# A change to a kernel

A Trainium2 kernel in raw Bass for eight cores. Each change is traced through the code before it is run; then its result is given, and at the end why.

## The inputs

From the reference program:

~~~python
D_MODEL = 2048
BATCH = 16
SEQ = 2048
DEPTH = 2
WIDTH_POOL = D_MODEL // 4
WIDTH_CONV = (3 * D_MODEL) // 8
WIDTH_SGU = D_MODEL - WIDTH_POOL - WIDTH_CONV
POOL_WINDOWS = (2, 4, 8, 16)
N_POOL_GROUPS = len(POOL_WINDOWS)
POOL_GROUP_DIM = WIDTH_POOL // N_POOL_GROUPS
CONV_WIDTH = 31
N_SGU_HEADS = 6
SGU_HEAD_DIM = WIDTH_SGU // N_SGU_HEADS
CHUNK = 128
D_FF = 4 * D_MODEL
IN_WIDTH = WIDTH_POOL + 2 * WIDTH_CONV + 2 * WIDTH_SGU
N_MOD = 6
LN_EPS = 1e-5
ALPHA = (2.0 * DEPTH) ** 0.25
BETA = (8.0 * DEPTH) ** -0.25
MOD_INIT = 0.5
kernel_name = 'hybrid_pool_conv_sgu_deepnorm_block'
def setup_inputs(seed: int = 0) -> dict:
    key = jax.random.key(seed)
    ks = jax.random.split(key, 24)
    f32 = jnp.float32
    nrm = lambda k, shape, s: jax.random.normal(k, shape, f32) * s
    L, D = DEPTH, D_MODEL
    return {
        'x': nrm(ks[0], (BATCH, SEQ, D), 1.0),
        'c': nrm(ks[1], (BATCH, D), 1.0),
        'w_mod': nrm(ks[2], (L, D, N_MOD * D), MOD_INIT * D ** -0.5),
        'b_mod': nrm(ks[3], (L, N_MOD * D), 0.02),
        'w_in': nrm(ks[4], (L, D, IN_WIDTH), D ** -0.5),
        'w_pool': nrm(ks[5], (L, N_POOL_GROUPS, POOL_GROUP_DIM, POOL_GROUP_DIM), POOL_GROUP_DIM ** -0.5),
        'ls_pool': 1.0 + nrm(ks[6], (L, WIDTH_POOL), 0.02),
        'conv_w': nrm(ks[7], (L, CONV_WIDTH, WIDTH_CONV), CONV_WIDTH ** -0.5),
        'conv_b': nrm(ks[8], (L, WIDTH_CONV), 0.02),
        'ln_conv_g': 1.0 + nrm(ks[9], (L, WIDTH_CONV), 0.02),
        'ln_conv_b': nrm(ks[10], (L, WIDTH_CONV), 0.02),
        'w_sgu': nrm(ks[11], (L, N_SGU_HEADS, CHUNK, CHUNK), CHUNK ** -0.5),
        'b_sgu': 1.0 + nrm(ks[12], (L, N_SGU_HEADS, CHUNK), 0.02),
        'ln_sgu_g': 1.0 + nrm(ks[13], (L, WIDTH_SGU), 0.02),
        'ln_sgu_b': nrm(ks[14], (L, WIDTH_SGU), 0.02),
        'w_out': nrm(ks[15], (L, D, D), BETA * D ** -0.5),
        'ln_mix_g': 1.0 + nrm(ks[16], (L, D), 0.02),
        'ln_mix_b': nrm(ks[17], (L, D), 0.02),
        'w_ff1': nrm(ks[18], (L, D, D_FF), D ** -0.5),
        'w_ff2': nrm(ks[19], (L, D_FF, D), BETA * D_FF ** -0.5),
        'ln_ff_g': 1.0 + nrm(ks[20], (L, D), 0.02),
        'ln_ff_b': nrm(ks[21], (L, D), 0.02),
    }
~~~

## The kernel

This version passes the check below. Parts that the changes do not touch are left out, as marked.

~~~python
import numpy as np
import concourse.bass as bass
import concourse.mybir as mybir
from concourse.bass_utils import run_bass_kernel_spmd
from contextlib import ExitStack
F32 = mybir.dt.float32
BF16 = mybir.dt.bfloat16
U8 = mybir.dt.uint8
I32 = mybir.dt.int32
F32R = mybir.dt.float32r
AF = mybir.ActivationFunctionType
ALU = mybir.AluOpType
D = 2048
KC = 16
T = 512
L_ALL = 2
SEQ = 2048
NSLOT = 44
SLOTE = 8192
ALPHA = (2.0 * L_ALL) ** 0.25
EPS = 1e-5
EPSM = EPS / (ALPHA * ALPHA)
NCORES = 8
NGC = 192
NTILE = 8
NR = 6
PHASES = [("M", 0), ("F", 0), ("M", 1), ("F", 1)]
class Sem:
    def __init__(self, h):
        self.h = h
        self.count = 0
class Region:
    _all = {}
    def __init__(self, space, lo, hi, name=""):
        self.space, self.lo, self.hi, self.name = space, lo, hi, name
        self.w = None
        self.r = {}
        self._ov = None
        self._ver = -1
        Region._all.setdefault(space, []).append(self)
    def overlaps(self):
        lst = Region._all[self.space]
        if self._ver != len(lst):
            self._ov = [o for o in lst if o.lo < self.hi and self.lo < o.hi]
            self._ver = len(lst)
        return self._ov
class Eng:
    def __init__(self, h, sem, is_pe=False):
        self.h, self.sem, self.is_pe = h, sem, is_pe
        self.known = {}
class K:
    def __init__(self, nc, es):
        self.nc, self.es = nc, es
        self.eng = {}
        for name, h in (("pe", nc.tensor), ("act", nc.scalar), ("dve", nc.vector),
                        ("pool", nc.gpsimd), ("sp", nc.sync)):
            self.eng[name] = Eng(h, self.newsem("e_" + name), is_pe=(name == "pe"))
    def newsem(self, name):
        return Sem(self.es.enter_context(self.nc.semaphore(name)))
    def _waits(self, E, reads, writes):
        deps = {}
        def add(tk):
            s, v = tk
            if deps.get(s, 0) < v:
                deps[s] = v
# ... lines 66 to 82 left out
    def op(self, eng, fn, reads=(), writes=(), inc=True):
        E = self.eng[eng]
        self._waits(E, reads, writes)
        ins = fn()
        v = E.sem.count + 1
        if inc:
            ins.then_inc(E.sem.h, 1)
            E.sem.count += 1
        for R in reads:
            if R.r.get(E.sem, 0) < v:
                R.r[E.sem] = v
        for R in writes:
            R.w = (E.sem, v)
            R.r = {}
        return ins
    def dma(self, q, out, in_, reads, writes, sem, **kw):
        E = self.eng[q]
        self._waits(E, reads, writes)
        ins = E.h.dma_start(out=out, in_=in_, **kw)
        ins.then_inc(sem.h, 16)
        sem.count += 16
        for R in reads:
            R.r[sem] = sem.count
        for R in writes:
            R.w = (sem, sem.count)
            R.r = {}
        return ins
    def dmas(self, q, pairs, reads, writes, sem):
        E = self.eng[q]
        self._waits(E, reads, writes)
        for out, in_ in pairs:
            E.h.dma_start(out=out, in_=in_).then_inc(sem.h, 16)
            sem.count += 16
        for R in reads:
            R.r[sem] = sem.count
        for R in writes:
            R.w = (sem, sem.count)
            R.r = {}
class Buf:
    def __init__(self, arena_ap, lo, nbytes, name):
        self.a, self.lo, self.nbytes, self.name = arena_ap, lo, nbytes, name
        self.reg = Region("sb", lo, lo + nbytes, name)
        self._subs = {}
    def v(self, dt, lo=0, n=None):
        esz = 4 if dt in (F32, I32, F32R) else (2 if dt == BF16 else 1)
        if n is None:
            n = (self.nbytes - lo) // esz
        return self.a[:, self.lo + lo:self.lo + lo + n * esz].bitcast(dt)
    def sub(self, lo, nbytes):
        key = (lo, nbytes)
        if key not in self._subs:
            self._subs[key] = Region("sb", self.lo + lo, self.lo + lo + nbytes, f"{self.name}[{lo}]")
        return self._subs[key]
NMS = 12
SLOT_COLS = [8192, 8192, 8192, 6144, 6144, 8192, 8192, 4096] + [8192] * 36
MOD_AFTER = {"M": [0, 2, 5, 6], "F": [15, 18, 21, 24]}
def _mod_plan():
    plan = {("M", 0, 0): [8, 9, 10, 11]}
    for t in range(6):
        plan[("M", 0, 2 + t)] = [12 + 2 * t, 13 + 2 * t]
    for t in range(6):
        plan[("F", 0, 2 + t)] = [24 + 4 * t + i for i in range(4)]
    return plan
def _cast_plan():
    plan, keep = {}, {}
    f0 = [NMS + s for s in range(32)]
    pre = f0[3::8]
    for i, g in enumerate(pre):
        plan[("M", 0, 4 + i)] = [g]
    for i, g in enumerate(g for g in f0 if g not in pre):
        keep[g] = (0, 1, 1, 2, 2, 3, 3)[i % 7]
    l1 = [NSLOT + s for s in range(NMS)]
    f1 = [NSLOT + NMS + s for s in range(32)]
    for i, g in enumerate(g for j, g in enumerate(f1) if j % 2):
        keep[g] = i % 4
    l1 += f1[0::2]
    for ti, n in ((3, 2), (4, 6), (5, 7), (6, 7), (7, 6)):
        plan[("F", 0, ti)], l1 = l1[:n], l1[n:]
    assert not l1
    for i, g in enumerate((0, 1, 2, 5, 3, 4, 6, 7, 8, 9, 10, 11)):
        keep[g] = (1, 0, 2)[i % 3]
    return plan, keep
def build_program():
    nc = bass.Bass("TRN2", target_bir_lowering=False)
    ntok = NTILE * T
    def dram(name, shape, dt, kind):
        return nc.dram_tensor(name, shape, dt, kind=kind).ap()
# ... lines 170 to 175 left out
    NPP = L_ALL * (24 * 8 + 6 * 3 + 4 + 16 * 4 + 12)
# ... lines 177 to 181 left out
    HW = 32 + SEQ
# ... lines 183 to 186 left out
    with es:
        k = K(nc, es)
        ARENA = 212800
        arena_t = es.enter_context(nc.sbuf_tensor("arena", [128, ARENA], U8))
        arena = arena_t[:, :]
        psum_t = es.enter_context(nc.psum_tensor("ps", [128, 8 * 512], F32))
        psum = psum_t[:, :]
        banks = [psum[:, i * 512:(i + 1) * 512] for i in range(8)]
        bank_r = [Region("ps", i * 2048, (i + 1) * 2048, f"bank{i}") for i in range(8)]
        rr = [0]
        def nextbank():
            i = rr[0] % 6
            rr[0] += 1
            return banks[i], bank_r[i]
        SUMB, SQB = 6, 7
        cur = [0]
        def alloc(name, nbytes):
            lo = (cur[0] + 63) // 64 * 64
            cur[0] = lo + nbytes
            assert cur[0] <= ARENA, (name, cur[0])
            return Buf(arena, lo, nbytes, name)
        HT = alloc("hT", 16384)
        PRE = alloc("pre", 32768)
        U0 = (cur[0] + 63) // 64 * 64
        cur[0] = U0 + 65536
        WR = [alloc(f"wr{i}", 8192) for i in range(NR)]
        uo = [U0]
        def ualloc(name, nbytes):
            lo = (uo[0] + 63) // 64 * 64
            uo[0] = lo + nbytes
            assert uo[0] <= U0 + 65536, (name, uo[0] - U0)
            return Buf(arena, lo, nbytes, name)
        YT = ualloc("yT", 16384)
        AT = ualloc("aT", 2 * 528 * 4)
        PT = ualloc("ptmp", 2 * 528 * 4)
        NR4 = 6
        R4 = Buf(arena, PRE.lo, NR4 * 4352, "r4")
        VLN = Buf(arena, AT.lo, 4 * 768 * 2, "vln")
        assert PT.lo + PT.nbytes - AT.lo >= 4 * 768 * 2
        VG = Buf(arena, PRE.lo + 6 * 2048, 4 * 768 * 4, "vg")
        XT = [ualloc(f"xt{i}", 2048) for i in range(7)]
        XB = ualloc("xb", 4 * 2048)
        HC = Buf(arena, XB.lo, 3 * 1024, "hcT")
        CW = ualloc("cw", 24 * 8 * 32 * 2)
        WMT = ualloc("wmt", 6 * 128 * 2)
        WPB = ualloc("wpb", 4 * 128 * 2)
        B2 = ualloc("b2", 6 * 128 * 4)
        WST32 = Buf(arena, XB.lo, 3072, "wst32")
        BSR = Buf(arena, XB.lo + 3072, 3072, "bsr")
        WP32 = Buf(arena, XB.lo + 6144, 2048, "wp32")
        H1 = Buf(arena, U0, 65536, "h1T")
        WMB = [Buf(arena, PRE.lo, 16384, "wmb0"), Buf(arena, PRE.lo + 16384, 16384, "wmb1"), HT]
        XN = WR[0:4]
        XI = alloc("xi", 4 * 2048)
        XR = alloc("xr", 4 * 2048)
        XO = alloc("xo", 2 * 2048)
        ACC = alloc("acc", 2 * 2048)
        ONE32 = alloc("one32", 512)
        TMPA = alloc("tmpa", 2048)
        FT = alloc("ft", 2 * 2048)
        XT += [alloc(f"xt{i}", 2048) for i in range(7, 10)]
        SQT = FT
        ID32 = alloc("id32", 512)
        I4 = alloc("i4", 128)
        ONEB = alloc("oneb", 256)
        PP = alloc("pp", NPP * 4)
        MOD2 = alloc("mod2", NGC * 2 * 4)
        DER = alloc("der", 4 * L_ALL * 32 * 4)
        INVC = alloc("invc", 4 * 16 * 4)
        AHALO = alloc("ahalo", 4 * 16 * 4)
        SMALL = alloc("small", 512)
        EPSB = alloc("eps", 16)
        BMD = alloc("bmd", NGC * 4)
        CSTAT = alloc("cstat", KC * 32 * 2)
        C2 = Buf(arena, FT.lo, 128, "c2")
        ONESF = ONE32
        IOTA = Buf(arena, FT.lo + 1024, 64, "iota")
        IOTF = Buf(arena, FT.lo + 1088, 64, "iotf")
        XT += [Buf(arena, b.lo + i * 2048, 2048, f"xt{b.name}{i}") for b in (XR, XO) for i in range(b.nbytes // 2048)]
        assert len(XT) == KC
        ppo = {}
        o = 0
# ... lines 269 to 272 left out
        assert o == NPP
        def ppv(nm, l, i0=0, n=1):
            o, per = ppo[nm]
            a = o + l * per + i0
            return PP.v(F32)[:, a:a + n]
# ... lines 278 to 289 left out
        r4sem = [k.newsem(f"r4_{i}") for i in range(NR4)]
# ... lines 291 to 296 left out
        R_hb = {(l, ti, c): Region("d_hb", (l * NTILE + ti) * 6 + c, (l * NTILE + ti) * 6 + c + 1, f"hb{l}_{ti}_{c}")
                for l in range(L_ALL) for ti in range(NTILE) for c in range(6)}
        items = [(ph, l, ti) for ph, l in PHASES for ti in range(NTILE)]
        mod_plan = _mod_plan()
        cast_plan, keep_at = _cast_plan()
        pre = PRE.v(F32).rearrange("p (k t) -> p k t", t=T)
        hT = HT.v(BF16).rearrange("p (k t) -> p k t", t=T)
        yT = YT.v(BF16).rearrange("p (k t) -> p k t", t=T)
        h1T = H1.v(BF16).rearrange("p (k t) -> p k t", t=T)
        aT = AT.v(F32).rearrange("p (g t) -> p g t", t=528)
# ... lines 307 to 309 left out
        ptmp = PT.v(F32).rearrange("p (i t) -> p i t", t=528)
        xi = XI.v(F32).rearrange("p (i t) -> p i t", t=T)
        xr_ = XR.v(F32).rearrange("p (i t) -> p i t", t=T)
        xo = XO.v(F32).rearrange("p (i t) -> p i t", t=T)
        acc = ACC.v(F32).rearrange("p (i t) -> p i t", t=T)
        accr = [ACC.sub(i * 2048, 2048) for i in range(2)]
        ft = FT.v(F32).rearrange("p (i t) -> p i t", t=T)
        sqt = SQT.v(BF16).rearrange("p (i t) -> p i t", t=2 * T)[:, :, 0:T]
        tmpa = TMPA.v(F32)
        id32, i4, oneb = ID32.v(F32), I4.v(F32), ONEB.v(BF16)
        wmt = WMT.v(BF16).rearrange("p (a t) -> p a t", t=128)
        wpb = WPB.v(BF16).rearrange("p (a t) -> p a t", t=128)
        b2 = B2.v(F32).rearrange("p (a t) -> p a t", t=128)
        ahalo = AHALO.v(F32).rearrange("p (g t) -> p g t", t=16)
        small = SMALL.v(F32)
        epsb = EPSB.v(F32)
        mod2 = MOD2.v(F32)
        der = DER.v(F32)
        cstat = CSTAT.v(BF16).rearrange("p (k m) -> p k m", m=32)
        selb = i4[:, 0:2]
        r4 = R4.v(BF16).rearrange("p (n g t) -> p n g t", g=4, t=544)
        cw = CW.v(BF16).rearrange("p (g m) -> p g m", m=32)
        def prr(kc):
            return PRE.sub(kc * 2048, 2048)
        def hr(kc):
            return HT.sub(kc * 1024, 1024)
        def yr(kc):
            return YT.sub(kc * 1024, 1024)
        def h1r(j):
            return H1.sub(j * 1024, 1024)
        def hcr(c):
            return HC.sub(c % 3 * 1024, 1024)
        def atr(s):
            return AT.sub(s * 2112, 2112)
        def xir(s):
            return XI.sub(s * 2048, 2048)
        def xrr(s):
            return XR.sub(s * 2048, 2048)
        def xor_(s):
            return XO.sub(s * 2048, 2048)
        def vgr(s):
            return VG.sub(s * 3072, 3072)
        def smr(s):
            return SMALL.sub(s * 128, 128)
        def ftr(s):
            return FT.sub(s * 2048, 2048)
        for buf, src in ((C2, c2_d), (BMD, bmod_d), (PP, pp_d)):
            k.dma("sp", buf.v(F32), src, [], [buf.reg], csem[(PP, C2, BMD).index(buf)])
# ... lines 358 to 361 left out
        def mod_all(l, m):
            gc = l * 96 + m * 16
            return mod2[:, gc * 2:(gc + 16) * 2].rearrange("p (k b) -> p k b", b=2)
        def modr(l, m):
            return MOD2.sub((l * 96 + m * 16) * 8, 128)
        def dr(idx, l):
            return DER.sub((idx * L_ALL + l) * 128, 128)
        def dv(idx, l):
            a = (idx * L_ALL + l) * 32
            return der[:, a:a + 32].rearrange("p (k b) -> p k b", b=2)
        def dsc(idx, l, kc, b):
            a = (idx * L_ALL + l) * 32 + kc * 2 + b
            return der[:, a:a + 1]
        def shv(l, m, kc, b):
            a = (l * 96 + m * 16 + kc) * 2 + b
            return mod2[:, a:a + 1]
        modt, MODT = acc[:, 0, :], accr[0]
        modq = []
        def mod_group(grp, *wbufs):
            n = KC // len(wbufs)
            bank, bankr = nextbank()
            for kc in range(KC):
                j, wbuf = kc % 4, wbufs[kc // n]
                wv = wbuf.v(BF16)[:, kc % n * 512:(kc % n + 1) * 512]
                k.op("pe", lambda kc=kc, j=j, bank=bank, wv=wv: nc.tensor.matmul(
                    bank[32 * j:32 * j + 32, :], lhsT=cstat[:, kc, :], rhs=wv,
                    start=(kc < 4), stop=(kc >= KC - 4)), [wbuf.reg, CSTAT.reg], [bankr], inc=(kc % n == n - 1))
            k.op("act", lambda bank=bank: nc.scalar.activation(out=modt, in_=bank, func=AF.Copy), [bankr], [MODT])
            modq.append(grp)
        def mod_fold():
            if not modq:
                return
            grp = modq.pop(0)
            bank, bankr = nextbank()
            for c4 in range(4):
                k.op("pe", lambda c4=c4, bank=bank: nc.tensor.matmul(
                    bank[:, c4 * 2:c4 * 2 + 2], lhsT=modt[:, c4 * 128:(c4 + 1) * 128], rhs=selb,
                    start=True, stop=True), [MODT, I4.reg], [bankr], inc=(c4 == 3))
            gc = grp * 4
            k.op("dve", lambda bank=bank, gc=gc: nc.vector.tensor_tensor(
                out=mod2[:, gc * 2:gc * 2 + 8].rearrange("p (c b) -> p c b", b=2),
                in0=bank[:, 0:8].rearrange("p (c b) -> p c b", b=2),
                in1=BMD.v(F32)[:, gc:gc + 4].unsqueeze(2).to_broadcast([128, 4, 2]), op=ALU.add),
                [bankr, BMD.reg], [MOD2.sub(gc * 8, 32)])
            l, m, q = grp // 24, (grp % 24) // 4, grp % 4
            if q == 3 and m in (1, 4):
                idx = S1M if m == 1 else S1F
                k.op("dve", lambda: nc.vector.tensor_scalar(out=dv(idx, l), in0=mod_all(l, m), scalar1=1.0,
                                                           scalar2=None, op0=ALU.add), [modr(l, m)], [dr(idx, l)])
            if q == 3 and m in (2, 5):
                idx = GMA if m == 2 else GFA
                k.op("dve", lambda: nc.vector.tensor_scalar(out=dv(idx, l), in0=mod_all(l, m), scalar1=1.0 / ALPHA,
                                                           scalar2=None, op0=ALU.mult), [modr(l, m)], [dr(idx, l)])
        stream = []
        for it in items:
# ... lines 417 to 422 left out
        st = {"issued": 0, "taken": 0}
        def half(s, h):
            n = SLOT_COLS[s] // (1 if s == 7 else 2)
            return slice(h * n, (h + 1) * n), n
        def w_issue():
# ... lines 428 to 444 left out
                    k.dma("sp", rb_.v(BF16)[:, 0:n], wb_d[rows, cols], [R_slot[g, h]], [rb_.reg], ringsem[i % NR])
            st["issued"] += 1
        def w_get(*key, hold=0):
            i = st["taken"]
            assert stream[i][:len(key)] == key, (stream[i], key)
            while st["issued"] <= min(i + NR - 1 - hold, len(stream) - 1):
                w_issue()
            st["taken"] += 1
            if key[0] == "w":
                _, l, s, h, ti = stream[i]
                g = l * NSLOT + s
                if keep_at.get(g, -1) == ti:
                    cols, n = half(s, h)
                    k.dma("sp", wb_d[g * 128:(g + 1) * 128, cols], WR[i % NR].v(BF16)[:, 0:n], [WR[i % NR].reg],
                          [R_slot[g, h]], stsem[i % NR])
            return WR[i % NR]
        def mod_here(it, s):
            mods = dict(zip(MOD_AFTER[it[0]], mod_plan.get(it, [])))
            if s in mods:
                mod_fold()
                a = w_get("mod", mods[s], 0)
                mod_group(mods[s], a, w_get("mod", mods[s], 1, hold=1))
        casts = {"n": 0, "queue": [], "credit": 0.0, "rate": 0.0}
        def cast_tile(it, ticks):
            while casts["queue"]:
                cast_one()
            casts["queue"] = [(g, h) for g in cast_plan.get(it, []) for h in range(1 if g % NSLOT == 7 else 2)]
            casts["credit"], casts["rate"] = 0.0, len(casts["queue"]) / (0.9 * ticks)
        def cast_one():
            g, h = casts["queue"].pop(0)
            s = castsem[casts["n"] % 8]
            casts["n"] += 1
            cols, n = half(g % NSLOT, h)
            rows = slice(g * 128, (g + 1) * 128)
            E = k.eng["pool"]
            if E.known.get(s, 0) < s.count:
                E.h.wait_ge(s.h, s.count)
                E.known[s] = s.count
            k.dma("pool", wb_d[rows, cols], wsl_d[rows, cols], [], [R_slot[g, h]], s, max_dma_last_dim=8192)
        later = []
        def step(n=1):
            for _ in range(n):
                if later:
                    later.pop(0)()
        def tick(n=1):
            casts["credit"] += casts["rate"] * n
            while casts["queue"] and casts["credit"] >= 1.0:
                casts["credit"] -= 1.0
                cast_one()
        def ln_stats(nfeat, eps_col, extra=None):
            inv = 1.0 / nfeat
            k.op("act", lambda: nc.scalar.activation(out=tmpa, in_=banks[SUMB], func=AF.Square, scale=inv),
                 [bank_r[SUMB]], [TMPA.reg])
            if extra:
                extra()
            k.op("dve", lambda: nc.vector.scalar_tensor_tensor(out=tmpa, in0=banks[SQB], scalar=inv, in1=tmpa,
                                                              op0=ALU.mult, op1=ALU.subtract),
                 [bank_r[SQB], TMPA.reg], [TMPA.reg])
            k.op("act", lambda: nc.scalar.activation(out=tmpa, in_=tmpa, func=AF.Sqrt,
                                                    bias=epsb[:, eps_col:eps_col + 1], scale=1.0),
                 [TMPA.reg, EPSB.reg], [TMPA.reg])
            k.op("dve", lambda: nc.vector.reciprocal(out=banks[SQB], in_=tmpa), [TMPA.reg], [bank_r[SQB]])
        xocnt = [0]
        def main_ln(it):
            ph, l, ti = it
            gname, bname = ("lnmg", "lnmb") if ph == "M" else ("lnfg", "lnfb")
            pi = PHASES.index((ph, l))
            lastp = pi == len(PHASES) - 1
            last = it == items[-1]
            def centre():
                k.op("act", lambda: nc.scalar.activation(out=ft[:, 0, :], in_=banks[SUMB], func=AF.Copy, scale=1.0 / D),
                     [bank_r[SUMB], TMPA.reg], [ftr(0)])
# ... lines 517 to 530 left out
            def store(q):
                k.dma("act", xs_d[pi + 1][ti * 128:(ti + 1) * 128, q * 2048:(q + 1) * 2048],
                      PRE.v(F32)[:, q * 2048:(q + 1) * 2048], [prr(q * 4 + j) for j in range(4)],
                      [R_xs[pi + 1, ti, q * 4 + j] for j in range(4)], presem[q])
            def put(kc):
                bank, bankr = nextbank()
                for tb in range(4):
                    k.op("pe", lambda tb=tb: nc.tensor.transpose(
                        bank[:, tb * 128:(tb + 1) * 128], pre[:, kc, tb * 128:(tb + 1) * 128], id32),
                        [prr(kc), ID32.reg], [bankr], inc=(tb == 3))
                s = xocnt[0] % 2
                xocnt[0] += 1
                k.op("act", lambda: nc.scalar.activation(out=xo[:, s, :], in_=bank, func=AF.Copy), [bankr], [xor_(s)])
                k.dma("sp", y_d[ti * T:(ti + 1) * T, kc * 128:(kc + 1) * 128].rearrange("(b p) f -> p b f", p=128),
                      xo[:, s, :].rearrange("p (b f) -> p b f", f=128), [xor_(s)], [R_y[ti, kc]], xosem[s])
            def one(kc):
                norm(kc)
                if lastp and kc >= 2:
                    put(kc - 2)
                if not lastp and kc % 4 == 1 and kc > 1:
                    store(kc // 4 - 1)
# ... lines 552 to 579 left out
        def parts():
            for i in range(2):
                k.op("act", lambda i=i: nc.scalar.activation(out=hl[:, i, 0, :], in_=acc[:, i, :], func=AF.Copy),
                     [accr[i]], [hlr[i]])
                k.op("pool", lambda i=i: nc.gpsimd.tensor_tensor(out=hl[:, i, 1, :], in0=acc[:, i, :],
                                                                in1=hl[:, i, 0, :], op=ALU.subtract),
                     [accr[i], hlr[i]], [hlr[i]])
        def stats():
            for i, bn in enumerate((SUMB, SQB)):
                for j in range(2):
                    k.op("pe", lambda i=i, j=j, bn=bn: nc.tensor.matmul(
                        banks[bn], lhsT=oneb, rhs=hl[:, i, j, :], start=(j == 0), stop=(j == 1)),
                        [ONEB.reg, hlr[i]], [bank_r[bn]], inc=(j == 1))
        def resid_load(it, oc):
            ph, l, ti = it
            pi = PHASES.index((ph, l))
            if pi == 0:
                return
            s = oc % 4
            k.dma("sp", xr_[:, s, :], xs_d[pi][ti * 128:(ti + 1) * 128, oc * T:(oc + 1) * T],
                  [R_xs[pi, ti, oc]], [xrr(s)], xrsem[s])
# ... lines 601 to 614 left out
        def h_first(it):
            ahead = 8 if it[:2] == PHASES[0] else 4
            for kc in range(ahead):
                h_load(it, kc)
        def h_next(it, kc):
            if it[:2] != PHASES[0]:
                ahead = kc + 4
            else:
                ahead = kc + 5 if kc % 4 == 3 else KC
            if ahead < KC:
                h_load(it, ahead)
        def h_turns(it, oc):
            if not it:
                return ()
            if it[:2] == PHASES[0]:
                return (oc,)
            return range(0 if oc == 0 else oc + 2, min(oc + 3, KC))
        def turn(kc):
            buf = (XI, XB)[kc // 4 % 2]
            bank, bankr = nextbank()
            for tb in range(4):
                c0 = tb * 512 + kc % 4 * 128
                k.op("pe", lambda tb=tb, c0=c0: nc.tensor.transpose(
                    bank[:, tb * 128:(tb + 1) * 128], buf.v(F32)[:, c0:c0 + 128], id32),
                    [buf.reg, ID32.reg], [bankr], inc=(tb == 3))
            return bank, bankr
# ... lines 641 to 663 left out
            k.dma("sp", XN[tb].v(F32), x_d[tb * 128:(tb + 1) * 128, :], [], [XN[tb].reg], xisem[tb])
# ... lines 665 to 679 left out
        def mixer_consts(l):
            for i, (buf, src) in enumerate(((WST32, wst_d[:, l * 768:(l + 1) * 768]), (WP32, wp_d[:, l * 512:(l + 1) * 512]),
                                            (BSR, bsr_d[l:l + 1, :].partition_broadcast(128)))):
                k.dma("sp", buf.v(F32), src, [], [buf.reg], lsem[i])
# ... lines 684 to 692 left out
            bsr = BSR.v(F32).rearrange("p (a t) -> p a t", t=128)
            def sums():
                for h0, n in ((0, 4), (4, 2)):
                    bank, bankr = nextbank()
                    k.op("pe", lambda: nc.tensor.matmul(
                        bank[:, 0:n * 128], lhsT=oneb, rhs=WMT.v(BF16)[:, h0 * 128:(h0 + n) * 128], start=True,
                        stop=True), [ONEB.reg, WMT.reg], [bankr])
                    for h in range(h0, h0 + n):
                        k.op("dve", lambda h=h: nc.vector.scalar_tensor_tensor(
                            out=b2[:, h, :], in0=bank[:, (h - h0) * 128:(h - h0 + 1) * 128], scalar=ppv("sgb", l, h),
                            in1=bsr[:, h, :], op0=ALU.mult, op1=ALU.add), [bankr, BSR.reg, PP.reg], [B2.reg])
            return sums
        sums0 = mixer_consts(0)
        def start_mod(grp):
            mod_group(grp, WMB[grp % 3])
            mod_fold()
            if grp + 3 < 8:
                g = grp + 3
                k.dma("pool", WMB[g % 3].v(BF16), wmod_d[g * 128:(g + 1) * 128, :], [], [WMB[g % 3].reg],
                      wmsem[g % 3], max_dma_last_dim=8192)
# ... lines 713 to 725 left out
        for kc in range(KC):
# ... lines 727 to 730 left out
            else:
                k.op("dve", lambda kc=kc: nc.vector.tensor_scalar(
                    out=hT[:, kc, :], in0=XT[kc].v(F32), scalar1=dsc(S1M, 0, kc, 0), scalar2=shv(0, 0, kc, 0),
                    op0=ALU.mult, op1=ALU.add), [XT[kc].reg, dr(S1M, 0), modr(0, 0)], [hr(kc)])
        def mm16(bank, bankr, wbuf, c, src, srcr, order=None):
            wv = wbuf.v(BF16)
            order = order or range(KC)
            for ki, kc in enumerate(order):
                e0 = (c % 2 * 16 + kc) * 128
                k.op("pe", lambda ki=ki, kc=kc, e0=e0: nc.tensor.matmul(
                    bank, lhsT=wv[:, e0:e0 + 128], rhs=src[:, kc, :], start=(ki == 0), stop=(ki == KC - 1)),
                    [wbuf.reg, srcr(kc)], [bankr], inc=(ki == KC - 1))
        def mm32(bank, bankr, wbuf, h, src, srcr):
            wv = wbuf.v(BF16)
            for j in range(32):
                kc = h * 32 + j
                k.op("pe", lambda j=j, kc=kc: nc.tensor.matmul(
                    bank, lhsT=wv[:, j * 128:(j + 1) * 128], rhs=src[:, kc, :], start=(kc == 0), stop=(kc == 63)),
                    [wbuf.reg, srcr(kc)], [bankr], inc=(j == 31))
        def mixer(it, nxt):
            ph, l, ti = it
            b = ti * T // SEQ
            seq_start = (ti * T) % SEQ == 0
            cast_tile(it, 50)
            sums = (sums0 if l == 0 else mixer_consts(l)) if ti == 0 else None
            def keep(c):
                r0, t0 = ((l * 2 + b) * 6 + c) * 128, 32 + (ti * T) % SEQ
                k.dma("sp", hb_d[r0:r0 + 128, t0:t0 + T], hcT[:, c % 3, :], [hcr(c)], [R_hb[l, ti, c]], hbsem[c % 3])
            def spread(c):
                n = c
                assert len(later) <= (11, 7, 7, 3, 3, 0)[c]
                r0, t0 = ((l * 2 + b) * 6 + c) * 128, 32 + (ti * T) % SEQ
                rows = hb_d[r0:r0 + 128, :].rearrange("(g p) t -> p g t", p=32)
                reg = R4.sub(n * 4352, 4352)
                if seq_start:
                    k.op("pool", lambda: nc.gpsimd.memset(r4[:, n, :, 4:36], 0.0), [], [reg])
                    k.dmas("sp", [(r4[32 * sh:32 * sh + 32, n, :, 32 + sh:544], rows[:, :, t0:t0 + T - sh])
                                  for sh in range(4)], [R_hb[l, ti, c]], [reg], r4sem[n])
                else:
                    k.dmas("sp", [(r4[32 * sh:32 * sh + 32, n, :, 4:544], rows[:, :, t0 - 28 - sh:t0 + T - sh])
                                  for sh in range(4)], [R_hb[l, ti - 1, c], R_hb[l, ti, c]], [reg], r4sem[n])
            SPREAD_AT = {5: 0, 7: 1, 8: 2, 9: 3, 11: 4}
            for ci in range(12):
                if ci % 2 == 0:
                    wbuf = w_get("w", l, ci // 4, ci // 2 % 2)
                c = ci // 2
                bank, bankr = nextbank()
                mm16(bank, bankr, wbuf, ci, hT, hr)
                fr = ftr(c % 2)
                if ci % 2 == 0:
                    k.op("act", lambda: nc.scalar.activation(out=ft[:, c % 2, :], in_=bank, func=AF.Sigmoid),
                         [bankr], [fr])
                else:
                    k.op("dve", lambda: nc.vector.tensor_tensor(
                        out=hcT[:, c % 3, :], in0=bank, in1=ft[:, c % 2, :], op=ALU.mult), [bankr, fr], [hcr(c)])
                step((1, 0)[ci] if ci < 2 else 2)
                tick()
                if ci % 2 == 1:
                    keep(c)
                if ci in SPREAD_AT:
                    spread(SPREAD_AT[ci])
                if ci % 4 == 1:
                    mod_fold()
                if ci == 5 and sums:
                    sums()
                if ci % 4 == 3:
                    mod_here(it, ci // 4)
            while later:
                step()
            def pool_scan(g):
                s = g % 2
                w = 2 << g
                src, srcr = aT[:, s, :], atr(s)
                c = 1
                i = 0
                while c < w:
                    dst, dstr = ptmp[:, i % 2, :], PT.sub((i % 2) * 2112, 2112)
                    k.op("dve", lambda src=src, dst=dst, c=c: nc.vector.tensor_tensor(
                        out=dst[:, 2 * c - 1:528], in0=src[:, 2 * c - 1:528], in1=src[:, c - 1:528 - c],
                        op=ALU.add), [srcr], [dstr])
                    src, srcr = dst, dstr
                    c *= 2
                    i += 1
                k.op("dve", lambda: nc.vector.scalar_tensor_tensor(
                    out=yT[:, g, :], in0=src[:, 16:528], scalar=1.0 / w, in1=aT[:, s, 16:528],
                    op0=ALU.mult, op1=ALU.subtract), [srcr, atr(s)], [yr(g)])
                if seq_start:
                    k.op("dve", lambda: nc.vector.tensor_tensor(
                        out=small[:, 96:112], in0=src[:, 16:32], in1=INVC.v(F32)[:, g * 16:(g + 1) * 16],
                        op=ALU.mult), [srcr, INVC.reg], [smr(3)])
                    k.op("dve", lambda: nc.vector.tensor_tensor(
                        out=yT[:, g, 0:16], in0=small[:, 96:112], in1=aT[:, s, 16:32], op=ALU.subtract),
                        [smr(3), atr(s)], [yr(g)])
                k.op("pool", lambda: nc.gpsimd.tensor_copy(out=ahalo[:, g], in_=aT[:, s, 512:528]),
                     [atr(s)], [AHALO.sub(g * 64, 64)])
            def pool_map(g):
                bank, bankr = nextbank()
                k.op("pe", lambda: nc.tensor.matmul(bank, lhsT=wpb[:, g, :], rhs=yT[:, g, :], start=True, stop=True),
                     [WPB.reg, yr(g)], [bankr])
                k.op("act", lambda: nc.scalar.activation(
                    out=yT[:, g, :], in_=bank, func=AF.Identity, scale=ppv("ls", l, g), bias=0.0),
                    [bankr, PP.reg], [yr(g)])
            def sgu(h):
# ... lines 834 to 840 left out
                k.op("dve", lambda: nc.vector.scalar_tensor_tensor(
                    out=ft[:, s, :].rearrange("p (b t) -> p b t", t=128),
                    in0=bank.rearrange("p (b t) -> p b t", t=128), scalar=ppv("sgg", l, h),
                    in1=b2[:, h, :].unsqueeze(1).to_broadcast([128, 4, 128]),
                    op0=ALU.mult, op1=ALU.add), [bankr, B2.reg, PP.reg], [ftr(s)])
                k.op("dve", lambda: nc.vector.tensor_tensor(
                    out=yT[:, 10 + h, :], in0=ft[:, s, :], in1=yT[:, 10 + h, :], op=ALU.mult),
                    [ftr(s), yr(10 + h)], [yr(10 + h)])
            for g in range(4):
                if g % 2 == 0:
                    wbuf = w_get("w", l, 5, g // 2)
                s = g % 2
                if seq_start:
                    k.op("pool", lambda: nc.gpsimd.memset(aT[:, s, 0:16], 0.0), [], [atr(s)])
                else:
                    k.op("pool", lambda: nc.gpsimd.tensor_copy(out=aT[:, s, 0:16], in_=ahalo[:, g]),
                         [AHALO.sub(g * 64, 64)], [atr(s)])
                bank, bankr = nextbank()
                mm16(bank, bankr, wbuf, g, hT, hr)
                k.op("act", lambda: nc.scalar.activation(out=aT[:, s, 16:528], in_=bank, func=AF.Copy),
                     [bankr], [atr(s)])
                if g == 0:
                    spread(5)
                    mod_fold()
                pool_scan(g)
                tick()
            mod_here(it, 5)
            cpend = []
            for c in range(6):
                bank, bankr = nextbank()
                for m in range(8):
                    for g in range(4):
                        k.op("pe", lambda m=m, g=g: nc.tensor.matmul(
                            bank[32 * g:32 * g + 32, :], lhsT=cw[:, (4 * c + g) * 8 + m, :],
                            rhs=r4[:, c, g, 32 - 4 * m:544 - 4 * m], start=(m == 0), stop=(m == 7)),
                            [CW.reg, R4.sub(c * 4352, 4352)], [bankr], inc=(m == 7 and g == 3))
                sr_ = ftr(c % 2)
                k.op("act", lambda: nc.scalar.activation(
                    out=yT[:, 4 + c, :], in_=bank, func=AF.Identity, bias=ppv("convb", l, c), scale=1.0),
                    [bankr, PP.reg], [yr(4 + c)])
                k.op("act", lambda: nc.scalar.activation(
                    out=sqt[:, c % 2, :], in_=bank, func=AF.Square, bias=ppv("convb", l, c), scale=1.0),
                    [bankr, PP.reg], [sr_])
                def cstats(c=c, sr_=sr_):
                    k.op("pe", lambda: nc.tensor.matmul(banks[SUMB], lhsT=oneb, rhs=yT[:, 4 + c, :],
                                                       start=(c == 0), stop=(c == 5)),
                         [ONEB.reg, yr(4 + c)], [bank_r[SUMB]], inc=(c == 5))
                    k.op("pe", lambda: nc.tensor.matmul(banks[SQB], lhsT=oneb, rhs=sqt[:, c % 2, :],
                                                       start=(c == 0), stop=(c == 5)),
                         [ONEB.reg, sr_], [bank_r[SQB]], inc=(c == 5))
                cpend.append(cstats)
                if len(cpend) > 1:
                    cpend.pop(0)()
                tick(2)
            mod_fold()
            def conv_norm(c):
                k.op("dve", lambda: nc.vector.scalar_tensor_tensor(
                    out=pre[:, c, :], in0=banks[SUMB], scalar=-1.0 / 768.0, in1=yT[:, 4 + c, :],
                    op0=ALU.mult, op1=ALU.add), [yr(4 + c), bank_r[SUMB]], [prr(c)])
                k.op("dve", lambda: nc.vector.tensor_tensor(out=pre[:, c, :], in0=banks[SQB],
                                                           in1=pre[:, c, :], op=ALU.mult),
                     [prr(c), bank_r[SQB]], [prr(c)])
            def conv_act(c):
                k.op("act", lambda: nc.scalar.activation(
                    out=yT[:, 4 + c, :], in_=pre[:, c, :], func=AF.Silu,
                    scale=ppv("lncg", l, c), bias=ppv("lncb", l, c)), [prr(c), PP.reg], [yr(4 + c)])
            cnorm = [cpend[0], lambda: ln_stats(768.0, 0)] + [lambda c=c: conv_norm(c) for c in range(6)]
            wz = [w_get("w", l, 3 + i // 2, i % 2, hold=i) for i in range(4)]
            SMR = [SMALL.sub(0, 384)]
            for tb in range(4):
                for half in range(2):
                    bank, bankr = nextbank()
                    for kc in range(KC):
                        wbuf = wz[half * 2 + kc // 8]
                        wv = wbuf.v(BF16)[:, kc % 8 * 384:(kc % 8 + 1) * 384]
                        k.op("pe", lambda kc=kc, wv=wv, bank=bank, tb=tb: nc.tensor.matmul(
                            bank[:, 0:384], lhsT=hT[:, kc, tb * 128:(tb + 1) * 128],
                            rhs=wv, start=(kc == 0), stop=(kc == KC - 1)),
                            [wbuf.reg, hr(kc)], [bankr], inc=(kc % 8 == 7))
                    if tb == 0 and half == 0:
                        cnorm.pop(0)()
                        cnorm.pop(0)()
                    k.op("act", lambda half=half, bank=bank: nc.scalar.activation(
                        out=vg[:, tb, half * 384:(half + 1) * 384], in_=bank[:, 0:384], func=AF.Gelu),
                        [bankr], [vgr(tb)])
                    if (tb, half) != (0, 0) and cnorm:
                        cnorm.pop(0)()
                sm = small[:, tb * 16:tb * 16 + 16]
# ... lines 929 to 1019 left out
        for n, it in enumerate(items):
# ... lines 1021 to 1028 left out
def _chunk_a(W, col):
    return W[:, col:col + 128].reshape(16, 128, 128).transpose(1, 0, 2).reshape(128, 2048)
def _slots_for_layer(w_in, w_out, w_ff1, w_ff2):
    sl = np.zeros((NSLOT, 128, SLOTE), np.float32)
    def put(s0, W, cols):
        for ci, col in enumerate(cols):
            sl[s0 + ci // 4][:, (ci % 4) * 2048:(ci % 4 + 1) * 2048] = _chunk_a(W, col)
# ... lines 1036 to 1048 left out
def _prep_shared(inp):
# ... lines 1050 to 1058 left out
    def pch(a, n):
        return f(a).reshape(L_ALL, n, 128).transpose(2, 0, 1)
# ... lines 1061 to 1071 left out
    return dict(slots=slots, wmod=wmod, bmod=bmod, cT=cT, pp=pp, bsr=bsr, wp=wp, wst=wst)
def _main_maps(sh, xs, batches):
    maps = []
    for r in range(len(xs)):
        c2 = np.ascontiguousarray(sh["cT"].reshape(128, 16, 16)[:, :, list(batches[r])].reshape(128, 32))
        maps.append({"x": xs[r], "wsl": sh["slots"], "wmod": sh["wmod"], "bmod": sh["bmod"], "c2": c2,
                     "pp": sh["pp"], "bsr": sh["bsr"], "wp": sh["wp"], "wst": sh["wst"]})
    return maps
def kernel(**inputs):
    x = np.asarray(inputs["x"], dtype=np.float32)
    B, S_, D_ = x.shape
    sh = _prep_shared(inputs)
    xs = [np.ascontiguousarray(x[2 * r:2 * r + 2].reshape(2 * S_, D_)) for r in range(NCORES)]
    nc = build_program()
    res = run_bass_kernel_spmd(nc, _main_maps(sh, xs, [(2 * r, 2 * r + 1) for r in range(NCORES)]),
                               core_ids=list(range(NCORES)))
    out = np.stack([np.asarray(res.results[r]["y"], dtype=np.float32).reshape(2, S_, D_) for r in range(NCORES)])
    return out.reshape(B, S_, D_)
~~~

## The check

Each version is built for the chip and then run in the instruction-level simulator with its race detector on. The run must end, and the outputs must be finite and agree with the reference within bounds. A version can fail by a data race, a semaphore race, a deadlock, NaN or inf, wrong values, a read of memory that it has not written, or a refusal by the build. The simulator fills memory that was never written with NaN and refuses most reads of bytes that still belong to an earlier tile. The race detector takes semaphore waits and drains, with what follows from them, as order. Queue order serves between TensorE's matmuls and transposes, except in the row-tile case below; on another engine it does not order a compute instruction's write after an earlier compute instruction's read, whatever the distance. It also counts as data races, when nothing orders them, two engines on one PSUM bank and 32-partition quadrant, reads included; two matmuls from different row tiles of one tiling mode into one bank and quadrant; and two Pool instructions in which different Q7 cores both read or both write the same 16 partitions, the cores being counted from each operand's start partition. A wait on an engine's compute instruction covers its earlier compute instructions. Most reads of SBUF or PSUM bytes last written under another tensor's name are refused, padding included.

## Change 1, to the kernel above

~~~diff
--- before.py
+++ after.py
@@ -135,20 +135,21 @@
         return self._subs[key]
 NMS = 12
 SLOT_COLS = [8192, 8192, 8192, 6144, 6144, 8192, 8192, 4096] + [8192] * 36
-MOD_AFTER = {"M": [0, 2, 5, 6], "F": [15, 18, 21, 24]}
+MOD_AFTER = {"M": [2, 5, 0, 6], "F": [18, 25]}
 def _mod_plan():
-    plan = {("M", 0, 0): [8, 9, 10, 11]}
+    plan = {("M", 0, 0): [9, 10, 8, 11]}
     for t in range(6):
-        plan[("M", 0, 2 + t)] = [12 + 2 * t, 13 + 2 * t]
+        plan[("M", 0, 1 + t)] = [12 + 2 * t, 13 + 2 * t]
     for t in range(6):
-        plan[("F", 0, 2 + t)] = [24 + 4 * t + i for i in range(4)]
+        plan[("F", 0, 2 + t)] = [24 + 2 * t, 25 + 2 * t]
+        plan[("M", 1, t)] = [36 + 2 * t, 37 + 2 * t]
     return plan
 def _cast_plan():
     plan, keep = {}, {}
     f0 = [NMS + s for s in range(32)]
     pre = f0[3::8]
     for i, g in enumerate(pre):
-        plan[("M", 0, 4 + i)] = [g]
+        plan[("M", 0, 2 + i)] = [g]
     for i, g in enumerate(g for g in f0 if g not in pre):
         keep[g] = (0, 1, 1, 2, 2, 3, 3)[i % 7]
     l1 = [NSLOT + s for s in range(NMS)]
@@ -159,8 +160,8 @@
     for ti, n in ((3, 2), (4, 6), (5, 7), (6, 7), (7, 6)):
         plan[("F", 0, ti)], l1 = l1[:n], l1[n:]
     assert not l1
-    for i, g in enumerate((0, 1, 2, 5, 3, 4, 6, 7, 8, 9, 10, 11)):
-        keep[g] = (1, 0, 2)[i % 3]
+    for g in range(NMS):
+        keep[g] = 0
     return plan, keep
 def build_program():
     nc = bass.Bass("TRN2", target_bir_lowering=False)
@@ -220,7 +221,6 @@
         AT = ualloc("aT", 2 * 528 * 4)
         PT = ualloc("ptmp", 2 * 528 * 4)
         NR4 = 6
-        R4 = Buf(arena, PRE.lo, NR4 * 4352, "r4")
         VLN = Buf(arena, AT.lo, 4 * 768 * 2, "vln")
         assert PT.lo + PT.nbytes - AT.lo >= 4 * 768 * 2
         VG = Buf(arena, PRE.lo + 6 * 2048, 4 * 768 * 4, "vg")
@@ -238,6 +238,8 @@
         WMB = [Buf(arena, PRE.lo, 16384, "wmb0"), Buf(arena, PRE.lo + 16384, 16384, "wmb1"), HT]
         XN = WR[0:4]
         XI = alloc("xi", 4 * 2048)
+        R4 = [Buf(arena, XI.lo, 4352, "r4_0"), Buf(arena, XB.lo + 3072, 4352, "r4_1")]
+        R4 += [Buf(arena, PRE.lo + i * 4352, 4352, f"r4_{i + 2}") for i in range(NR4 - 2)]
         XR = alloc("xr", 4 * 2048)
         XO = alloc("xo", 2 * 2048)
         ACC = alloc("acc", 2 * 2048)
@@ -245,7 +247,6 @@
         TMPA = alloc("tmpa", 2048)
         FT = alloc("ft", 2 * 2048)
         XT += [alloc(f"xt{i}", 2048) for i in range(7, 10)]
-        SQT = FT
         ID32 = alloc("id32", 512)
         I4 = alloc("i4", 128)
         ONEB = alloc("oneb", 256)
@@ -314,7 +315,6 @@
         acc = ACC.v(F32).rearrange("p (i t) -> p i t", t=T)
         accr = [ACC.sub(i * 2048, 2048) for i in range(2)]
         ft = FT.v(F32).rearrange("p (i t) -> p i t", t=T)
-        sqt = SQT.v(BF16).rearrange("p (i t) -> p i t", t=2 * T)[:, :, 0:T]
         tmpa = TMPA.v(F32)
         id32, i4, oneb = ID32.v(F32), I4.v(F32), ONEB.v(BF16)
         wmt = WMT.v(BF16).rearrange("p (a t) -> p a t", t=128)
@@ -327,7 +327,7 @@
         der = DER.v(F32)
         cstat = CSTAT.v(BF16).rearrange("p (k m) -> p k m", m=32)
         selb = i4[:, 0:2]
-        r4 = R4.v(BF16).rearrange("p (n g t) -> p n g t", g=4, t=544)
+        r4 = [b.v(BF16).rearrange("p (g t) -> p g t", t=544) for b in R4]
         cw = CW.v(BF16).rearrange("p (g m) -> p g m", m=32)
         def prr(kc):
             return PRE.sub(kc * 2048, 2048)
@@ -469,7 +469,7 @@
             while casts["queue"]:
                 cast_one()
             casts["queue"] = [(g, h) for g in cast_plan.get(it, []) for h in range(1 if g % NSLOT == 7 else 2)]
-            casts["credit"], casts["rate"] = 0.0, len(casts["queue"]) / (0.9 * ticks)
+            casts["credit"], casts["rate"] = 0.0, len(casts["queue"]) / (0.75 * ticks)
         def cast_one():
             g, h = casts["queue"].pop(0)
             s = castsem[casts["n"] % 8]
@@ -487,8 +487,10 @@
                 if later:
                     later.pop(0)()
         def tick(n=1):
-            casts["credit"] += casts["rate"] * n
-            while casts["queue"] and casts["credit"] >= 1.0:
+            casts["credit"] = min(casts["credit"] + casts["rate"] * n, 2.0)
+            if any(key[0] == "mod" for key in stream[st["taken"]:st["issued"] + 2]):
+                return
+            if casts["queue"] and casts["credit"] >= 1.0:
                 casts["credit"] -= 1.0
                 cast_one()
         def ln_stats(nfeat, eps_col, extra=None):
@@ -757,19 +759,18 @@
                 r0, t0 = ((l * 2 + b) * 6 + c) * 128, 32 + (ti * T) % SEQ
                 k.dma("sp", hb_d[r0:r0 + 128, t0:t0 + T], hcT[:, c % 3, :], [hcr(c)], [R_hb[l, ti, c]], hbsem[c % 3])
             def spread(c):
-                n = c
-                assert len(later) <= (11, 7, 7, 3, 3, 0)[c]
+                assert len(later) <= (19, 19, 11, 7, 7, 3)[c]
                 r0, t0 = ((l * 2 + b) * 6 + c) * 128, 32 + (ti * T) % SEQ
                 rows = hb_d[r0:r0 + 128, :].rearrange("(g p) t -> p g t", p=32)
-                reg = R4.sub(n * 4352, 4352)
+                reg = R4[c].reg
                 if seq_start:
-                    k.op("pool", lambda: nc.gpsimd.memset(r4[:, n, :, 4:36], 0.0), [], [reg])
-                    k.dmas("sp", [(r4[32 * sh:32 * sh + 32, n, :, 32 + sh:544], rows[:, :, t0:t0 + T - sh])
-                                  for sh in range(4)], [R_hb[l, ti, c]], [reg], r4sem[n])
+                    k.op("pool", lambda: nc.gpsimd.memset(r4[c][:, :, 4:36], 0.0), [], [reg])
+                    k.dmas("sp", [(r4[c][32 * sh:32 * sh + 32, :, 32 + sh:544], rows[:, :, t0:t0 + T - sh])
+                                  for sh in range(4)], [R_hb[l, ti, c]], [reg], r4sem[c])
                 else:
-                    k.dmas("sp", [(r4[32 * sh:32 * sh + 32, n, :, 4:544], rows[:, :, t0 - 28 - sh:t0 + T - sh])
-                                  for sh in range(4)], [R_hb[l, ti - 1, c], R_hb[l, ti, c]], [reg], r4sem[n])
-            SPREAD_AT = {5: 0, 7: 1, 8: 2, 9: 3, 11: 4}
+                    k.dmas("sp", [(r4[c][32 * sh:32 * sh + 32, :, 4:544], rows[:, :, t0 - 28 - sh:t0 + T - sh])
+                                  for sh in range(4)], [R_hb[l, ti - 1, c], R_hb[l, ti, c]], [reg], r4sem[c])
+            SPREAD_AT = {3: 0, 5: 1, 8: 2, 10: 3, 11: 4}
             for ci in range(12):
                 if ci % 2 == 0:
                     wbuf = w_get("w", l, ci // 4, ci // 2 % 2)
@@ -787,12 +788,12 @@
                 tick()
                 if ci % 2 == 1:
                     keep(c)
+                if ci == 4 and sums:
+                    sums()
                 if ci in SPREAD_AT:
                     spread(SPREAD_AT[ci])
                 if ci % 4 == 1:
                     mod_fold()
-                if ci == 5 and sums:
-                    sums()
                 if ci % 4 == 3:
                     mod_here(it, ci // 4)
             while later:
@@ -860,38 +861,35 @@
                 k.op("act", lambda: nc.scalar.activation(out=aT[:, s, 16:528], in_=bank, func=AF.Copy),
                      [bankr], [atr(s)])
                 if g == 0:
+                    mod_fold()
+                if g == 1:
                     spread(5)
-                    mod_fold()
                 pool_scan(g)
                 tick()
-            mod_here(it, 5)
-            cpend = []
+            k.op("dve", lambda: nc.vector.memset(tmpa, 0.0), [], [TMPA.reg])
             for c in range(6):
                 bank, bankr = nextbank()
                 for m in range(8):
                     for g in range(4):
                         k.op("pe", lambda m=m, g=g: nc.tensor.matmul(
                             bank[32 * g:32 * g + 32, :], lhsT=cw[:, (4 * c + g) * 8 + m, :],
-                            rhs=r4[:, c, g, 32 - 4 * m:544 - 4 * m], start=(m == 0), stop=(m == 7)),
-                            [CW.reg, R4.sub(c * 4352, 4352)], [bankr], inc=(m == 7 and g == 3))
-                sr_ = ftr(c % 2)
+                            rhs=r4[c][:, g, 32 - 4 * m:544 - 4 * m], start=(m == 0), stop=(m == 7)),
+                            [CW.reg, R4[c].reg], [bankr], inc=(m == 7 and g == 3))
+                sqd, sqr = (acc[:, 1, :], accr[1]) if c == 0 else (ft[:, c % 2, :], ftr(c % 2))
                 k.op("act", lambda: nc.scalar.activation(
                     out=yT[:, 4 + c, :], in_=bank, func=AF.Identity, bias=ppv("convb", l, c), scale=1.0),
                     [bankr, PP.reg], [yr(4 + c)])
                 k.op("act", lambda: nc.scalar.activation(
-                    out=sqt[:, c % 2, :], in_=bank, func=AF.Square, bias=ppv("convb", l, c), scale=1.0),
-                    [bankr, PP.reg], [sr_])
-                def cstats(c=c, sr_=sr_):
-                    k.op("pe", lambda: nc.tensor.matmul(banks[SUMB], lhsT=oneb, rhs=yT[:, 4 + c, :],
-                                                       start=(c == 0), stop=(c == 5)),
-                         [ONEB.reg, yr(4 + c)], [bank_r[SUMB]], inc=(c == 5))
-                    k.op("pe", lambda: nc.tensor.matmul(banks[SQB], lhsT=oneb, rhs=sqt[:, c % 2, :],
-                                                       start=(c == 0), stop=(c == 5)),
-                         [ONEB.reg, sr_], [bank_r[SQB]], inc=(c == 5))
-                cpend.append(cstats)
-                if len(cpend) > 1:
-                    cpend.pop(0)()
+                    out=sqd, in_=bank, func=AF.Square, bias=ppv("convb", l, c), scale=1.0),
+                    [bankr, PP.reg], [sqr])
+                k.op("dve", lambda: nc.vector.scalar_tensor_tensor(
+                    out=tmpa, in0=bank, scalar=ppv("convb", l, c), in1=tmpa, op0=ALU.add,
+                    op1=ALU.add), [bankr, PP.reg, TMPA.reg], [TMPA.reg])
+                if c > 0:
+                    k.op("pool", lambda: nc.gpsimd.tensor_tensor(out=acc[:, 1, :], in0=acc[:, 1, :], in1=sqd,
+                                                                op=ALU.add), [accr[1], sqr], [accr[1]])
                 tick(2)
+            mod_here(it, 5)
             mod_fold()
             def conv_norm(c):
                 k.op("dve", lambda: nc.vector.scalar_tensor_tensor(
@@ -904,7 +902,11 @@
                 k.op("act", lambda: nc.scalar.activation(
                     out=yT[:, 4 + c, :], in_=pre[:, c, :], func=AF.Silu,
                     scale=ppv("lncg", l, c), bias=ppv("lncb", l, c)), [prr(c), PP.reg], [yr(4 + c)])
-            cnorm = [cpend[0], lambda: ln_stats(768.0, 0)] + [lambda c=c: conv_norm(c) for c in range(6)]
+            def cstats():
+                for bn, src, srcr in ((SUMB, tmpa, TMPA.reg), (SQB, acc[:, 1, :], accr[1])):
+                    k.op("pe", lambda: nc.tensor.matmul(banks[bn], lhsT=ONE32.v(F32), rhs=src, start=True, stop=True),
+                         [ONE32.reg, srcr], [bank_r[bn]])
+            cnorm = [cstats, lambda: ln_stats(768.0, 0)] + [lambda c=c: conv_norm(c) for c in range(6)]
             wz = [w_get("w", l, 3 + i // 2, i % 2, hold=i) for i in range(4)]
             SMR = [SMALL.sub(0, 384)]
             for tb in range(4):
~~~

### Trace

1. Hunks in order.
- `MOD_AFTER`, `_mod_plan`, `_cast_plan`: new slots for mod groups, casts and `keep`; weight ring, `castsem`, `wb_d`.
- `R4` becomes six Bufs: `r4_0` at `XI.lo`, `r4_1` at `XB.lo+3072`, `r4_2..5` at `PRE.lo + i*4352`.
- `SQT` and `sqt` removed; `r4` becomes a list of views.
- `cast_tile` rate and `tick`: credit capped at 2.0, one cast per tick, none near a "mod" stream entry.
- `spread`: per-buffer regions, new `later` limits, `SPREAD_AT = {3: 0, 5: 1, 8: 2, 10: 3, 11: 4}`; `sums()` moves to ci 4.
- `spread(5)` moves to g == 1.
- Conv loop: DVE memset of `tmpa`; ACT Square into `acc[:,1]` or `ft`; new DVE read of `bank`; Pool add into `acc[:,1]`; `mod_here(it, 5)` moves after the loop.
- `cstats`: two fp32 matmuls with `ONE32` into banks 6 and 7.

2. Mod plan. Is any group missing? Tile (M,0,0) maps slot 2→9, 5→10, 0→8, 6→11, so the order is 8 (ci 3), 9 (ci 11), 10, 11. Groups 8..11 are l=0, m=2, and `GMA` is derived at q == 3, group 11, the last one. Groups 12..23 fall in M,0 tiles 1..6, ahead of F,0. Groups 24..35 (l=1, m 0..2) fall in F,0 tiles 2..7. Groups 36..47 fall in M,1 tiles 0..5, ahead of F,1. All 40 groups are placed once. The stream builder, `ffn` and `w_issue` are left out, so the final fold of group 35 and the `w_get` assert cannot be followed.

3. Casts. `keep[g] = 0` stores each M,0 slot on tile 0 through `k.dma(..., [R_slot[g, h]], stsem)`, and the ring load lists `R_slot[g, h]` as its read. A cast skipped by `tick` stays queued, and the next `cast_tile` drains it with `while casts["queue"]: cast_one()`. Whether the (F,0,7) casts are traced before a ring prefetch reads them depends on the left-out `w_issue`.

4. Placement of `R4`. `r4_0` is 4352 of XI's 8192 bytes. `r4_1` covers XB bytes 3072..7423 of 8192. It begins where `HC` (3×1024) ends and overlaps `BSR` (3072..6143) and `WP32` (6144..8191). `r4_2..5` take PRE bytes 0..17407. No allocation grows.

5. Is `BSR` overwritten before it is read? `sums()` reads `bsr` at ci 4 with `BSR.reg` declared, and `spread(1)` writes `r4_1` at ci 5 with `R4[1].reg`. The regions overlap, so `Region.overlaps` lists them. The `WP32` cast lies in the left-out part of `mixer_consts`, which is called before the loop.

6. `spread` against `keep` and the `hcT` slots. `keep(c)` runs at ci 2c+1: 1, 3, 5, 7, 9, 11. Spreads 0..4 come at ci 3, 5, 8, 10, 11, each after its keep, and spread 5 comes at g == 1. `hb_d` is therefore written first each time.

7. `later` against PRE. Steps pop 1, 0, then 2 per ci.
- With 19 entries at the start, 14 remain at ci 3, 10 at ci 5, 4 at ci 8 and 0 at ci 10. All are within (19, 19, 11, 7, 7, 3).
- The old asserts bound the start: ≤7 after 13 pops at ci 7 gives ≤20. With 20, ci 8 leaves 5, which is ≤11.
- The first PRE overwrite was at ci 5 under limit 11 and is now at ci 8, so it comes later. The asserts hold.

8. Written before read. The matmul rhs `r4[c][:, g, 32-4m:544-4m]` spans columns 32..543 at m=0 and 4..515 at m=7. At `seq_start` the memset covers 4..35 and the DMAs cover 32+sh..543. Otherwise the DMA covers 4..543. All names are views of the one `arena` tensor, so no foreign-name read arises.

9. Accumulators.
- `tmpa` is zeroed under `TMPA.reg`, then read and written for c = 0..5.
- `acc[:,1]` is written by ACT at c=0. Pool adds `ft[:,1]`, `ft[:,0]`, … `ft[:,1]` for c = 1..5.
- The ACT write of `ft[:,1]` at c=3 declares `ftr(1)`, whose reader at c=1 was Pool.
- `mod_group` writes `acc[:,0]` only.
- The Pool operands are all SBUF and start at partition 0.
- `cstats` uses fp32 lhsT and rhs with N=512 into one bank each, with `start=True`. The lambdas run at once inside `k.op`, so `bn` and `src` bind correctly.
- `ln_stats` writes `tmpa` after reading bank 6, which the matmul that read `tmpa` produced.
- The fill of `ONE32` is in left-out lines.

10. The new DVE instruction in the conv loop. For trip c=0, with `bank` from `nextbank()`:
- PE issues 32 matmuls. The last one increments `e_pe` to a value v, and `bankr.w = (e_pe, v)`.
- ACT Identity has `in_=bank`, reads `[bankr, PP.reg]` and writes `[yr(4)]`.
- ACT Square has `in_=bank`, reads `[bankr, PP.reg]` and writes `[accr[1]]`.
- DVE `scalar_tensor_tensor(out=tmpa, in0=bank, ...)` reads `[bankr, PP.reg, TMPA.reg]` and writes `[TMPA.reg]`.

The operand is legal, with one PSUM tensor input. All three readers cover 128 partitions, so all four quadrants of the same bank.

11. Does anything order the DVE read after the ACT reads?
- The DVE instruction touches `bankr` and `PP` as reads only. Their recorded writers are PE and the constant DMA.
- It writes `TMPA`, whose writer is the DVE memset with an emptied reader list.
- It names neither `yr(4)` nor `accr[1]`, the regions ACT writes.
- In `op`, a read records only `R.r[E.sem] = v`.
- No printed region carries a write dependency from these ACT instructions to this DVE instruction.

12. Can a wait still come from `_waits`? Its body is left out. The printed code offers one comparison. In `main_ln.centre`, ACT reads bank 6 and also lists `TMPA.reg` as a read, which is an order on the same engine. In `ln_stats`, ACT reads bank 6 while DVE reads bank 7, chained through `TMPA`. `conv_norm` reads bank 6 on DVE after that chain. `Region` keeps a `space` field, but its only printed use is to group overlaps. Every printed cross-engine use of a bank is linked by a written region, and the new read is not.

13. Indirect order. DVE's earlier waits on `e_act` come from `pool_scan(3)`, covering the `aT` copy, which precedes the conv loop. ACT's two reads at c=0 wait on PE and on old users of `yr(4)` and `accr[1]`, never on the new DVE instruction. Both engines are released by `e_pe >= v`. The same holds at c=2 and c=5, where DVE adds only its own `tmpa` chain. The Pool add follows ACT but does not gate DVE.

14. The rule. The Trainium skill, "PSUM — Partial Sum Buffer", states that a ScalarE read and a VectorE read of one bank and quadrant at once raise `PSUM_COLLISION` and mostly return wrong data. The check counts this pairing as a data race, reads included. In the old loop only ACT read this bank.

15. Removed block. The PE `cstats` reads of `yr(4+c)` and `ftr` go away. `ftr` now has the Pool reader, and `yr(4+c)` is read by `conv_norm` with its region declared.

16. Weighing. The unordered ACT and DVE reads of the conv bank occur on the first tile at c=0 and are unordered on every schedule unless the unseen `_waits` serialises readers of a bank. The scheduling hunks hold up in the printed lines, with residual risk in the left-out ones. The forecast is a PSUM bank conflict reported as a data race.

Verdict before the run: it fails with a data race (chance of passing: 30 in 100).

### Result

The version failed with a data race.

~~~text
PsumBankConflict: PSUM bank conflict (core 0): DVE READ(ps) and the earlier Activation READ(ps) both use PSUM bank 0, partitions 0-31, and nothing orders them: the earlier instruction is Activation instruction #31 and engine DVE is only synchronized with Activation instructions through #29.
Prior Instruction I-1113 : ACT Activation out=[dt.float32@arena_set+46592:[[53200, 128], [1, 512]]] in=[dt.float32@ps_set:[[4096, 128], [1, 512]], dt.float32@arena_set+50912:[[53200, 128], [1, 1]], 1, 0] func=ActivationFunctionType.Square  update:S[e_act]++1
Current Instruction I-1116 : DVE TensorScalarPtr out=[dt.float32@arena_set+47232:[[53200, 128], [1, 512]]] in=[dt.float32@ps_set:[[4096, 128], [1, 512]], dt.float32@arena_set+50912:[[53200, 128], [1, 1]], dt.float32@arena_set+47232:[[53200, 128], [1, 512]]] op0=AluOpType.add reverse0=False op1=AluOpType.add reverse1=False apply_transpose=False is_tensor_scalar_addr=False is_scalar_tensor_tensor=True is_tensor_tensor_scan=False negate_second_output=False  update:S[e_dve]++1
~~~

## Trying a fix

Steps 10 to 14 found it: Activation #31 is the Square I-1113, I-1116 the conv loop's DVE add on bank 0, synchronized only through #29. The DVE add must name a region that Square writes: `sqr`, whose wait also covers the Identity, #30.

~~~diff
--- before.py
+++ after.py
@@ -885,5 +885,5 @@
                 k.op("dve", lambda: nc.vector.scalar_tensor_tensor(
                     out=tmpa, in0=bank, scalar=ppv("convb", l, c), in1=tmpa, op0=ALU.add,
-                    op1=ALU.add), [bankr, PP.reg, TMPA.reg], [TMPA.reg])
+                    op1=ALU.add), [bankr, PP.reg, TMPA.reg, sqr], [TMPA.reg])
                 if c > 0:
                     k.op("pool", lambda: nc.gpsimd.tensor_tensor(out=acc[:, 1, :], in0=acc[:, 1, :], in1=sqd,
~~~

With `sqr` among its reads, the DVE add waits for the Square on every trip, whichever buffer holds the squares. It also becomes a reader that the Pool add, for `acc[:, 1, :]`, or a later Square, for `ft`, must await; both are traced later, so no cycle arises. No space changes. The left-out mod folds, ring loads and uses of `XI` could still hide a second fault, but the patch probably suffices. Chance of passing: 80 in 100.

The patched version passed the check.

The run confirms that the added wait leaves no fault that the check reports; the patched version was not run on a chip. The patch cures the fault and keeps the change whole, giving up the overlap of the DVE read with the ACT reads. "The DVE add must name a region that Square writes" is too strict: ordering the ACT reads after the DVE read would also serve.

## Why change 1 failed

The deciding rule comes from the Trainium skill, "PSUM — Partial Sum Buffer": two engines on one bank and quadrant at once collide, read against read included. A chip would be harmed where the two reads overlap: that page reports `PSUM_COLLISION`, status 1004 and mostly wrong data for the readers (not run on a chip). Before the change, ACT alone read the conv bank, and the sums came from matmuls on `yT` and `sqt` in SBUF.

The trace in hindsight. Steps 10 to 14 decided it. The message settles step 12's doubt: the left-out `_waits` did not order the readers of a bank.

Step 7, "≤7 after 13 pops at ci 7 gives ≤20", gives the right bound: the old asserts at ci 5 (≤11 after 9 pops) and ci 9 (≤3 after 17 pops) also give 20, and those at ci 8 and ci 11 are looser. From 20, ci 3 leaves 15 and ci 8 leaves 5, so the finding stands.

Steps 2, 3, 5 and 9 rested partly on left-out lines; the patched version keeps those hunks, the `tmpa` memset and accumulation of step 9 included, and passes.

The message prints no value of `c`, but it bears out step 16's c=0: the Square writes at 46592, 640 fp32 elements below `tmpa` at 47232, which is `acc[:, 1]` (2048 bytes, then the 512 of `ONE32`), and `sqd` is `acc[:, 1]` only at `c == 0`.

To carry over. When a change adds a VectorE or ScalarE access to a PSUM bank, check that waits or drains, directly or through what follows from them, order it against every other engine's access to the same bank and quadrant, reads included. A dependency tracker that orders only around writes leaves read against read on one bank and quadrant unordered, unless some other region links the two instructions.
